# Woven (Winograd) gate/up groups extended to the second FFN section, with the corner sums of the following quads pass moved into the Vector engine's weave

A Trainium2 kernel in raw Bass, reviewed for correctness before it was run.

## The reference

~~~python
import math
import jax, jax.numpy as jnp
from jax import lax
import numpy as np
D_MODEL = 1024
BATCH = 1
SEQ = 512
DEPTH = 2
MEM_LEN = 256
N_EVEN = (DEPTH + 1) // 2
N_ODD = DEPTH // 2
MIX_WIDTH = D_MODEL
EPS = 1e-6
Q_BLOCK = 128
HGRN_DIM = 128
HGRN_WIDTH = MIX_WIDTH // 2
HGRN_HEADS = HGRN_WIDTH // HGRN_DIM
HGRN_CHUNK = 64
DIFF_WIDTH = MIX_WIDTH - HGRN_WIDTH
DIFF_HEADS = 4
DIFF_V_DIM = DIFF_WIDTH // DIFF_HEADS
DIFF_QK_DIM = DIFF_V_DIM // 2
FOX_WIDTH = MIX_WIDTH // 2
FOX_HEADS = 8
FOX_DIM = FOX_WIDTH // FOX_HEADS
CONV_CH = MIX_WIDTH - FOX_WIDTH
CONV_WIDTH = 31
XATTN_HEADS = 4
XATTN_DIM = D_MODEL // XATTN_HEADS
D_FF = 2816
EVEN_IN = 4 * HGRN_WIDTH + 3 * DIFF_WIDTH
EVEN_SPLITS = [HGRN_WIDTH, 2 * HGRN_WIDTH, 3 * HGRN_WIDTH, 4 * HGRN_WIDTH,
               4 * HGRN_WIDTH + DIFF_WIDTH, 4 * HGRN_WIDTH + 2 * DIFF_WIDTH]
ODD_IN = 3 * FOX_WIDTH + FOX_HEADS + 2 * CONV_CH
ODD_SPLITS = [FOX_WIDTH, 2 * FOX_WIDTH, 3 * FOX_WIDTH, 3 * FOX_WIDTH + FOX_HEADS,
              3 * FOX_WIDTH + FOX_HEADS + CONV_CH]
kernel_name = "hybrid_hgrn2_diffattn_fox_conformer_trunk"
def rms_norm(x, g):
    xf = x.astype(jnp.float32)
    y = xf * lax.rsqrt(jnp.mean(xf * xf, axis=-1, keepdims=True) + EPS)
    return (y * g.astype(jnp.float32)).astype(x.dtype)
def layer_norm(x, g, b):
    xf = x.astype(jnp.float32)
    mu = jnp.mean(xf, axis=-1, keepdims=True)
    var = jnp.mean(jnp.square(xf - mu), axis=-1, keepdims=True)
    y = (xf - mu) * lax.rsqrt(var + EPS) * g.astype(jnp.float32) + b.astype(jnp.float32)
    return y.astype(x.dtype)
def swiglu(x, w_gate, w_up, w_down):
    return (jax.nn.silu(x @ w_gate) * (x @ w_up)) @ w_down
def to_heads(t, n_heads):
    b, s, _ = t.shape
    return t.reshape(b, s, n_heads, -1).transpose(0, 2, 1, 3)
def from_heads(t):
    b, n, s, d = t.shape
    return t.transpose(0, 2, 1, 3).reshape(b, s, n * d)
def alibi_slopes(n):
    return jnp.asarray(2.0 ** (-8.0 * np.arange(1, n + 1) / n), jnp.float32)
def causal_block_attention(q, k, v, bias_fn):
    seq = q.shape[2]
    scale = q.shape[-1] ** -0.5
    outs = []
    for blk in range(seq // Q_BLOCK):
        q0, q1 = blk * Q_BLOCK, (blk + 1) * Q_BLOCK
        logits = jnp.einsum('bgtd,bgsd->bgts', q[:, :, q0:q1], k[:, :, :q1]).astype(jnp.float32) * scale
        logits = logits + bias_fn(q0, q1)
        t_pos = jnp.arange(q0, q1)[:, None]
        s_pos = jnp.arange(q1)[None, :]
        logits = jnp.where(s_pos <= t_pos, logits, -jnp.inf)
        p = jax.nn.softmax(logits, axis=-1).astype(v.dtype)
        outs.append(jnp.einsum('bgts,bgsv->bgtv', p, v[:, :, :q1]))
    return jnp.concatenate(outs, axis=2)
def hgrn2_mixer(q, f_logit, inp, gate, lb, norm_g):
    f32 = jnp.float32
    bsz, seq, _ = q.shape
    lbh = jnp.maximum(lb.astype(f32), 0.0).reshape(HGRN_HEADS, 1, HGRN_DIM)
    z = to_heads(f_logit.astype(f32), HGRN_HEADS)
    logf = jnp.logaddexp(jnp.log(lbh), jnp.log1p(-lbh) + jax.nn.log_sigmoid(z))
    k = -jnp.expm1(logf)
    qh = to_heads(q.astype(f32), HGRN_HEADS)
    vh = to_heads(inp.astype(f32), HGRN_HEADS)
    nc = seq // HGRN_CHUNK
    def chunks(t):
        return t.reshape(bsz, HGRN_HEADS, nc, HGRN_CHUNK, -1).transpose(2, 0, 1, 3, 4)
    causal = jnp.tril(jnp.ones((HGRN_CHUNK, HGRN_CHUNK), bool))[:, :, None]
    def step(state, xs):
        qc, kc, vc, lfc = xs
        b = jnp.cumsum(lfc, axis=-2)
        decay = jnp.exp(jnp.where(causal, b[..., :, None, :] - b[..., None, :, :], -jnp.inf))
        scores = jnp.einsum('bhtd,bhsd,bhtsd->bhts', qc, kc, decay)
        o = (jnp.einsum('bhts,bhsv->bhtv', scores, vc)
             + jnp.einsum('bhtd,bhdv->bhtv', qc * jnp.exp(b), state))
        b_end = b[..., -1:, :]
        state = (jnp.exp(b_end)[..., 0, :, None] * state
                 + jnp.einsum('bhsd,bhsv->bhdv', kc * jnp.exp(b_end - b), vc))
        return state, o
    s0 = jnp.zeros((bsz, HGRN_HEADS, HGRN_DIM, HGRN_DIM), f32)
    _, o = lax.scan(step, s0, (chunks(qh), chunks(k), chunks(vh), chunks(logf)))
    o = o.transpose(1, 0, 3, 2, 4).reshape(bsz, seq, HGRN_HEADS, HGRN_DIM)
    o = rms_norm(o, norm_g.reshape(HGRN_HEADS, HGRN_DIM))
    o = o.reshape(bsz, seq, HGRN_WIDTH) * jax.nn.silu(gate.astype(f32))
    return o.astype(q.dtype)
def diff_attention(q, k, v, lam_p, norm_g, layer_idx):
    f32 = jnp.float32
    bsz, seq, _ = q.shape
    def split_maps(t):
        return t.reshape(bsz, seq, 2 * DIFF_HEADS, DIFF_QK_DIM).transpose(0, 2, 1, 3)
    vh = jnp.repeat(to_heads(v, DIFF_HEADS), 2, axis=1)
    slopes = jnp.repeat(alibi_slopes(DIFF_HEADS), 2)
    def alibi(q0, q1):
        t_pos = jnp.arange(q0, q1, dtype=f32)[:, None]
        s_pos = jnp.arange(q1, dtype=f32)[None, :]
        return -slopes[None, :, None, None] * (t_pos - s_pos)
    o = causal_block_attention(split_maps(q), split_maps(k), vh, alibi)
    o = o.reshape(bsz, DIFF_HEADS, 2, seq, DIFF_V_DIM).astype(f32)
    lam_init = 0.8 - 0.6 * math.exp(-0.3 * layer_idx)
    lp = lam_p.astype(f32)
    lam = jnp.exp(jnp.sum(lp[0] * lp[1])) - jnp.exp(jnp.sum(lp[2] * lp[3])) + lam_init
    o = o[:, :, 0] - lam * o[:, :, 1]
    o = rms_norm(o.transpose(0, 2, 1, 3), norm_g.reshape(DIFF_HEADS, DIFF_V_DIM)) * (1.0 - lam_init)
    return o.reshape(bsz, seq, DIFF_WIDTH).astype(q.dtype)
def even_mixer(hn, w_in, w_out, lb, hgrn_g, lam_p, diff_g, layer_idx):
    proj = hn @ w_in
    a_q, a_f, a_i, a_g, b_q, b_k, b_v = jnp.split(proj, EVEN_SPLITS, axis=-1)
    ya = hgrn2_mixer(a_q, a_f, a_i, a_g, lb, hgrn_g)
    yb = diff_attention(b_q, b_k, b_v, lam_p, diff_g, layer_idx)
    return jnp.concatenate([ya, yb], axis=-1) @ w_out
def odd_mixer(hn, w_in, w_out, f_bias, conv_w, conv_b, ln_g, ln_b):
    f32 = jnp.float32
    proj = hn @ w_in
    c_q, c_k, c_v, c_f, d_a, d_g = jnp.split(proj, ODD_SPLITS, axis=-1)
    logf = jax.nn.log_sigmoid(c_f.astype(f32) + f_bias.astype(f32))
    cum_f = jnp.cumsum(logf, axis=1).transpose(0, 2, 1)
    def forget_bias(q0, q1):
        return cum_f[:, :, q0:q1, None] - cum_f[:, :, None, :q1]
    yc = from_heads(causal_block_attention(to_heads(c_q, FOX_HEADS), to_heads(c_k, FOX_HEADS),
                                           to_heads(c_v, FOX_HEADS), forget_bias))
    u = d_a * jax.nn.sigmoid(d_g)
    conv = lax.conv_general_dilated(u, conv_w[:, None, :].astype(u.dtype), window_strides=(1,),
                                    padding=[(CONV_WIDTH - 1, 0)],
                                    dimension_numbers=('NWC', 'WIO', 'NWC'),
                                    feature_group_count=CONV_CH) + conv_b.astype(u.dtype)
    yd = jax.nn.silu(layer_norm(conv, ln_g, ln_b))
    return jnp.concatenate([yc.astype(hn.dtype), yd.astype(hn.dtype)], axis=-1) @ w_out
def cross_attention(hn, mem, mem_g, w_q, w_kv, w_o):
    q = to_heads(hn @ w_q, XATTN_HEADS)
    k, v = jnp.split(rms_norm(mem, mem_g) @ w_kv, 2, axis=-1)
    kh, vh = to_heads(k, XATTN_HEADS), to_heads(v, XATTN_HEADS)
    logits = jnp.einsum('bhtd,bhsd->bhts', q, kh).astype(jnp.float32) * (XATTN_DIM ** -0.5)
    p = jax.nn.softmax(logits, axis=-1).astype(vh.dtype)
    return from_heads(jnp.einsum('bhts,bhsv->bhtv', p, vh)) @ w_o
def setup_inputs(seed: int = 0) -> dict:
    key = jax.random.key(seed)
    ks = jax.random.split(key, 32)
    f32 = jnp.float32
    def nrm(k, shape, scale):
        return scale * jax.random.normal(k, shape, f32)
    def gain(k, shape):
        return 1.0 + 0.02 * jax.random.normal(k, shape, f32)
    return {
        "x": nrm(ks[0], (BATCH, SEQ, D_MODEL), 1.0),
        "mem": nrm(ks[1], (BATCH, MEM_LEN, D_MODEL), 1.0),
        "ffn_norm_pre": gain(ks[2], (DEPTH, 2, D_MODEL)),
        "ffn_norm_post": gain(ks[3], (DEPTH, 2, D_MODEL)),
        "ffn_w_gate": nrm(ks[4], (DEPTH, 2, D_MODEL, D_FF), D_MODEL ** -0.5),
        "ffn_w_up": nrm(ks[5], (DEPTH, 2, D_MODEL, D_FF), D_MODEL ** -0.5),
        "ffn_w_down": nrm(ks[6], (DEPTH, 2, D_FF, D_MODEL), D_FF ** -0.5),
        "mix_norm_pre": gain(ks[7], (DEPTH, D_MODEL)),
        "mix_norm_post": gain(ks[8], (DEPTH, D_MODEL)),
        "even_w_in": nrm(ks[9], (N_EVEN, D_MODEL, EVEN_IN), D_MODEL ** -0.5),
        "even_w_out": nrm(ks[10], (N_EVEN, MIX_WIDTH, D_MODEL), MIX_WIDTH ** -0.5),
        "hgrn_lb_logits": nrm(ks[11], (N_EVEN, HGRN_WIDTH), 0.5),
        "hgrn_norm_g": gain(ks[12], (N_EVEN, HGRN_WIDTH)),
        "diff_lambda": nrm(ks[13], (N_EVEN, 4, DIFF_QK_DIM), 0.1),
        "diff_norm_g": gain(ks[14], (N_EVEN, DIFF_WIDTH)),
        "odd_w_in": nrm(ks[15], (N_ODD, D_MODEL, ODD_IN), D_MODEL ** -0.5),
        "odd_w_out": nrm(ks[16], (N_ODD, MIX_WIDTH, D_MODEL), MIX_WIDTH ** -0.5),
        "fox_f_bias": 2.0 + nrm(ks[17], (N_ODD, FOX_HEADS), 0.1),
        "conv_w": nrm(ks[18], (N_ODD, CONV_WIDTH, CONV_CH), CONV_WIDTH ** -0.5),
        "conv_b": nrm(ks[19], (N_ODD, CONV_CH), 0.02),
        "conv_ln_g": gain(ks[20], (N_ODD, CONV_CH)),
        "conv_ln_b": nrm(ks[21], (N_ODD, CONV_CH), 0.02),
        "xattn_norm_pre": gain(ks[22], (DEPTH, D_MODEL)),
        "xattn_norm_post": gain(ks[23], (DEPTH, D_MODEL)),
        "mem_norm_g": gain(ks[24], (DEPTH, D_MODEL)),
        "xattn_w_q": nrm(ks[25], (DEPTH, D_MODEL, D_MODEL), D_MODEL ** -0.5),
        "xattn_w_kv": nrm(ks[26], (DEPTH, D_MODEL, 2 * D_MODEL), D_MODEL ** -0.5),
        "xattn_w_o": nrm(ks[27], (DEPTH, D_MODEL, D_MODEL), D_MODEL ** -0.5),
    }
def reference(x, mem, ffn_norm_pre, ffn_norm_post, ffn_w_gate, ffn_w_up, ffn_w_down,
              mix_norm_pre, mix_norm_post,
              even_w_in, even_w_out, hgrn_lb_logits, hgrn_norm_g, diff_lambda, diff_norm_g,
              odd_w_in, odd_w_out, fox_f_bias, conv_w, conv_b, conv_ln_g, conv_ln_b,
              xattn_norm_pre, xattn_norm_post, mem_norm_g, xattn_w_q, xattn_w_kv, xattn_w_o):
    lb_all = jnp.cumsum(jax.nn.softmax(hgrn_lb_logits.astype(jnp.float32), axis=0), axis=0)
    lb_all = lb_all - lb_all[0]
    def half_ffn(h, l, j):
        y = swiglu(rms_norm(h, ffn_norm_pre[l, j]), ffn_w_gate[l, j], ffn_w_up[l, j], ffn_w_down[l, j])
        return h + 0.5 * rms_norm(y, ffn_norm_post[l, j])
    h = x
    for l in range(DEPTH):
        h = half_ffn(h, l, 0)
        hn = rms_norm(h, mix_norm_pre[l])
        if l % 2 == 0:
            e = l // 2
            y = even_mixer(hn, even_w_in[e], even_w_out[e], lb_all[e], hgrn_norm_g[e],
                           diff_lambda[e], diff_norm_g[e], l)
        else:
            o = l // 2
            y = odd_mixer(hn, odd_w_in[o], odd_w_out[o], fox_f_bias[o], conv_w[o], conv_b[o],
                          conv_ln_g[o], conv_ln_b[o])
        h = h + rms_norm(y, mix_norm_post[l])
        y = cross_attention(rms_norm(h, xattn_norm_pre[l]), mem, mem_norm_g[l],
                            xattn_w_q[l], xattn_w_kv[l], xattn_w_o[l])
        h = h + rms_norm(y, xattn_norm_post[l])
        h = half_ffn(h, l, 1)
    return h
_drawn_inputs = setup_inputs
def setup_inputs(seed=0):
    import zlib
    import numpy as np
    out = dict(_drawn_inputs(seed))
    spreads = {}
    factors = {'ffn_norm_post': 3.301,
     'mix_norm_post': 3.229,
     'hgrn_norm_g': 6.443,
     'diff_lambda': 5.752,
     'diff_norm_g': 4.855,
     'fox_f_bias': 64.0,
     'conv_b': 4.166,
     'conv_ln_g': 32.907,
     'conv_ln_b': 32.947,
     'xattn_norm_pre': 3.721,
     'xattn_norm_post': 3.747}
    for name, (base, spread) in spreads.items():
        noise = np.random.default_rng([zlib.crc32(name.encode()), seed]).standard_normal(out[name].shape)
        drawn = base * np.exp(spread * noise) if base else spread * noise
        out[name] = __import__('jax').numpy.asarray(drawn.astype(out[name].dtype))
    for name, factor in factors.items():
        out[name] = (out[name] * factor).astype(out[name].dtype)
    return out
~~~

## The kernel before

This version passed the check below.

Parts that the change does not touch are left out, as marked.

~~~python
import math
from collections import Counter
import numpy as np
import concourse.bass as bass
from concourse import mybir
D = 1024
SEQ = 512
MEM = 256
FF = 2816
DEPTH = 2
assert (DEPTH + 1) // 2 == 1
P = 128
KT = D // P
TT = SEQ // P
MT = MEM // P
EPS = 1e-6
KV_GROUPS = 2 * D // 256
GC = 512
PK = 2
RAW_SLOTS = 4
SPLIT_SLOTS = 4
LOOKAHEAD = 3
HEAD = 128
HALF = SEQ // 2
FOX_HEADS = 8
CONV_W = 31
CONV_T = 4
FF_GROUPS = ((0, 3), (3, 3), (6, 5))
QUADS = 3
N_FF = FF // 256
MID_SLOTS = QUADS
S1, S2, S3, S4, A12, A22, A11 = range(7)
WOVEN = (6, 7, 8, 9, 10)
WOVEN_UNITS = ("B11", "T1", "T2", "B21", "T3", "B22", "T4")
WOVEN_SUMS = ("T1", "T2", "T3", "T4")
WOVEN_CORNERS = ("B11", "B12", "B22", "B21")
WOVEN_BY_DMA = ("B11", "B21")
NEG = -1e30
FFN_PRE, MIX_PRE, X_PRE = 0, 32, 48
MEM_G, HGRN_G, DIFF_G, CONV_B, LN_G, LN_B, CONV_TAPS = 64, 80, 84, 88, 92, 96, 100
N_VEC = CONV_TAPS + CONV_W * CONV_T
def quad_units():
    early, late = range(QUADS - 1), QUADS - 1
    out = [(name, q) for name in ("T1", "B11", "B21") for q in early]
    out += [("B11", late), ("B21", late), ("T1", late)]
    return out + [(name, q) for name in ("T2", "B22", "T3", "T4") for q in range(QUADS)]
def quad_pieces():
    units = quad_units()
    corners, sums = units[:3 * QUADS], units[3 * QUADS:]
    return [part[n:n + 2] for part in (corners, sums) for n in range(0, len(part), 2)]
def piece_of(unit):
    return unit // 2 if unit < 3 * QUADS else (3 * QUADS + 1) // 2 + (unit - 3 * QUADS) // 2
def stages():
    out = []
    def ffn(l, j):
        for n, (_, ng) in enumerate(FF_GROUPS):
            out.append(("gate_up", l, (j, n), ng, KT // PK))
            if n < len(FF_GROUPS) - 1:
                out.append(("quads", l, (j, n), 1, len(quad_pieces())))
            else:
                out.append(("down", l, (j, n), 2, ng))
    for l in range(DEPTH):
        ffn(l, 0)
        out.append(("even_in", l, None, 7, 4) if l % 2 == 0 else ("odd_in", l, None, 6, 4))
        late = l % 2
        out.append(("kv", l, None, KV_GROUPS - late, 2))
        out.append(("mix_out", l, "late_kv" if late else None, 2, 4))
        out.append(("xq", l, None, 2, 4))
        out.append(("xo", l, None, 2, 4))
        ffn(l, 1)
    return out
EVEN_COLS = [("a_f", 512), ("a_q", 0), ("a_g", 1536), ("a_i", 1024), ("b_q", 2048), ("b_k", 2560), ("b_v", 3072)]
ODD_COLS = [("d_g", 2056), ("c_f", 1536), ("d_a", 1544), ("c_q", 0), ("c_k", 512), ("c_v", 1024)]
TOKEN_MAJOR = ("a_i", "b_v", "c_v")
LEVELS = [64, 32, 16, 8, 4, 2, 1]
CROSS = [(1, 0), (2, 1), (3, 2), (2, 0), (3, 1), (3, 0)]
CROSS_SLOT = [0, 2, 1, 3]
O_BANK = [6, 7, 4, 5]
def build(nc, A, out, h_kept, mem_kept):
    f32, f32r, bf16, i8 = mybir.dt.float32, mybir.dt.float32r, mybir.dt.bfloat16, mybir.dt.int8
    ALU, ACT, AX = mybir.AluOpType, mybir.ActivationFunctionType, mybir.AxisListType
    MUL, ADD, SUB = ALU.mult, ALU.add, ALU.subtract
    LAM_INIT = 0.8 - 0.6 * math.exp(-0.3 * 0)
    FLOAT = 4
    top = [(int(nc.sbuf_base) + 511) // 512 * 512]
    def place(name, shape, dt=f32, at=None, size=FLOAT):
        n = (int(np.prod(shape[1:])) * size + 31) // 32 * 32
        if at is None:
            at = top[0]
            top[0] += n
        assert at + n <= nc.sbuf_usable_end, (name, at + n - nc.sbuf_usable_end)
        return nc.alloc_sbuf_tensor_at(name, shape, dt, offset=at)
    NB = 4 * SEQ
# ... lines 94 to 156 left out
    MID = MID_SLOTS * 7 * HALF
# ... lines 158 to 184 left out
    UN = CONV_T * (U0 + SEQ)
# ... lines 186 to 210 left out
    PS = nc.alloc_psum_tensor("ps", [P, 8, 512], f32)
# ... lines 212 to 216 left out
    def sem(name):
        return nc.alloc_semaphore(name)
# ... lines 219 to 265 left out
    STAGES = stages()
    R21, R22, R11, R12 = range(4)
    S_HELD_IN = [R22, R11, R21, R12]
    S_MADE = [0, 2, 1, 3]
    S_HIGH_AT = [6, 7, 8, 9]
    low_part = lambda n: lo_aside[:, lo_by_dma[n][1]] if n in lo_by_dma and lo_by_dma[n][1] < 2 else wlo[:, n % SPLIT_SLOTS]
    s_low = lambda s: s_lo_early[:, s] if s < 3 else s_lo_last[:]
    SQUARES_AT = [5, 9, 13]
    SPREAD_AT = [1, 2, 3, 4, 6, 10, 14]
    SCALED_AT = [n + 2 for n in SPREAD_AT]
    HI_AT = [n + 1 for n in SCALED_AT[:4]]
    ADDED = 4
    TOKENS = [slice(0, HALF), slice(HALF, SEQ)]
    KV_PIECES = 2 * KV_GROUPS
    MEAN_AT = 14
    FOX_KV_AT = [0, 1, 2, 4, 5, 6, 8, 9, 10, 11, 12, 13, 14, 15]
    A_GROUPS = 4
# ... lines 283 to 288 left out
    def woven(kind, l, arg, g):
        return scaled_rows(kind, l, arg) and FF_GROUPS[arg[1]][0] + g in WOVEN
    def group_pieces(kind, g, n, arg=None, l=0):
        return len(WOVEN_UNITS) if woven(kind, l, arg, g) else 1 if kind == "odd_in" and ODD_COLS[g][0] == "c_f" else \
# ... lines 293 to 309 left out
    def post_scale(kind):
        return 2.0 if kind == "down" else 1.0
    def opens_scaled(n_stage):
        return n_stage + 1 < len(STAGES) and STAGES[n_stage + 1][0] == "gate_up"
    def opens(n_stage):
        return n_stage + 1 < len(STAGES)
    def tile(t):
        return slice(t * P, (t + 1) * P)
    def columns(g):
        return slice(g * GC, (g + 1) * GC)
    raw_of, raw_split, passes = [], [], []
    sum_at, lo_by_dma, woven_base, woven_group = {}, {}, [], {}
    for n_stage, (kind, l, arg, ng, n) in enumerate(STAGES):
        if kind != "quads":
            for g in range(ng):
# ... lines 325 to 337 left out
                for i, name in enumerate(WOVEN_BY_DMA):
                    lo_by_dma[unit[name]] = len(woven_base), i
                woven_group[n_stage, g] = len(woven_base)
                woven_base.append(base)
            continue
# ... lines 343 to 346 left out
    def woven_first_of(w):
        return w // len(WOVEN) * len(WOVEN)
    def await_lo(eng, n):
        if n in lo_by_dma:
# ... lines 351 to 355 left out
    def await_raw(eng, n):
        eng.wait_ge(raw_full[n % RAW_SLOTS], 32 * (n // RAW_SLOTS + 1))
    pass_of = {base: k for k, (base, _, _) in enumerate(passes)}
    units_at = {base + i: (k, units) for k, (base, _, _) in enumerate(passes) for i, units in enumerate(quad_pieces())}
    READS = ["P1", "P2", "P5", "P6", "P3a", "P3b", "P7a", "P7b", "P4a", "P4b"]
    COPIES = ["P1", "P5", "P6", "P4a", "P4b"]
    DONE = 13
# ... lines 363 to 377 left out
    SUMS = ["T1", "T2 early", "T3 early", "T4 early", "T2 late", "T3 late", "T4 late"]
    def sum_made(k, name, q):
        return len(SUMS) * k + 1 + SUMS.index(name if name == "T1" else name + (" late" if q == QUADS - 1 else " early"))
    def loaded_corners(k):
        return 16 * QUADS * (k + 1)
# ... lines 383 to 401 left out
    class Engine:
# ... lines 403 to 406 left out
        def run(self, ins, s=None, n=1):
            s = self.chain if s is None else s
            self.made[s.name] += n
            ins.then_inc(s, n)
# ... lines 411 to 427 left out
    def _(sp):
# ... lines 429 to 519 left out
        piece = ended = loads = 0
        for n_stage, (kind, l, arg, ng, np_) in enumerate(STAGES):
            first_piece = piece
            if kind == "gate_up":
                j, n = arg
                g0 = FF_GROUPS[n][0]
                after = piece + stage_pieces(kind, l, arg, ng, np_)
                for g in range(ng):
                    for kp in range(4):
# ... lines 529 to 539 left out
                        loads += 1
                        if piece and after in pass_of and g == (2 if n == 0 else 1) and kp < 3:
                            load_corners(pass_of[after], l, j, (kp,))
                        if scaled_rows(kind, l, arg) and n == 0 and (g, kp) == (1, 1):
                            keep_h()
                    if g == ng - 1 and not piece:
                        load_corners(0, l, j)
                piece = after
                continue
            if kind == "quads":
# ... lines 550 to 556 left out
            for g in range(ng):
                for n_piece in range(group_pieces(kind, g, np_, arg)):
                    late = arg == "late_kv" and g == 0
                    kp = (0, 1, 0, 1, 2, 3)[n_piece] if late else n_piece
                    if late and n_piece in (2, 3):
                        src = four_rows(A["xattn_w_kv"][l], 4 * kp, (KV_GROUPS - 1) * 256)
                    elif kind == "down":
# ... lines 564 to 580 left out
            if ends_sublayer(kind, arg):
# ... lines 582 to 587 left out
                ended += 1
                if opens_scaled(n_stage):
                    _, l_next, (j_next, _), _, _ = STAGES[n_stage + 1]
                    sp.dma_start(pre_gain[:], A["ffn_norm_pre"][l_next, j_next:j_next + 1].broadcast_to([P, D])).then_inc(pre_gain_loaded, 16)
        assert piece == total_pieces
# ... lines 593 to 598 left out
    def _(pool):
        E = Engine(pool, pool_step)
# ... lines 601 to 621 left out
        def make_tables():
# ... lines 623 to 648 left out
            E.run(g.tensor_copy(level_mask[:, len(LEVELS), :], ident[:]), tables_ready)
        for n_stage, (kind, l, arg, ng, np_) in enumerate(STAGES):
            base_piece = E.piece
            for n in range(base_piece, base_piece + stage_pieces(kind, l, arg, ng, np_)):
# ... lines 653 to 666 left out
            elif kind == "odd_in":
# ... lines 668 to 676 left out
                E.seen[ring_squared.name] += CONV_T
            elif ends_sublayer(kind, arg) and opens_scaled(n_stage):
                power(1, 0)
                input_power(0)
# ... lines 681 to 690 left out
    def _(act):
        E = Engine(act, scalar_step)
        a = nc.scalar.activation
        def split(n):
            slot = n % SPLIT_SLOTS
            if raw_of[n] is None:
                split_units(n, slot)
                return
# ... lines 699 to 707 left out
            gains = piece_gain[n]
            if gains is None:
                a(flat(whi[:, slot]), flat(raw[:, from_slot]), ACT.Copy).then_inc(hi_made, 1)
                return
# ... lines 712 to 760 left out
        def square_tile(kind, bank, t, done):
# ... lines 762 to 765 left out
            square_result(kind, bank, t, 1)
        def close_sublayer(kind, n, n_stage):
            first, second = 4 * (E.group % 2), 4 * ((E.group + 1) % 2)
            done = E.piece + SPLIT_SLOTS
# ... lines 770 to 779 left out
            def next_h(t):
                E.await_(h_ready)
                act.wait_ge(h_squared, E.made[h_squared.name])
                square_h(t, h_scratch[:])
            if not opens(n_stage):
                for t in range(TT):
                    square_tile(kind, second, t, done + n)
# ... lines 787 to 880 left out
        def attention(n_steps, n_blocks, o_copy, exponents, probsT, meanwhile=None, kv_layer=None, started=False,
# ... lines 882 to 884 left out
            for i in range(n_steps + 2):
# ... lines 886 to 905 left out
                if i >= TT + 2 and (i - TT - 2) % TT == 0 and (i - TT - 2) // TT < y_parts:
                    E.own()
                    input_hi((i - TT - 2) // TT)
                if meanwhile is not None:
                    meanwhile(i)
            if kv_layer is not None:
                E.piece += len(kv_at)
        r = 0
# ... lines 914 to 953 left out
        def sums_high(step):
# ... lines 955 to 962 left out
            E.run(a(s_hi[:, s], corner_sums[:, S_HELD_IN[s]], ACT.Copy), s_hi_ready)
        def weave(w, group, mids, held_mid):
            base, bank = woven_base[w], 4 * (group % 2)
            x_out, z_out = [PS[:, b, :].rearrange("p (f n) -> p f n", f=2) for b in (bank, bank + 2)]
# ... lines 967 to 970 left out
            split_next()
            if held_mid is not None:
                plain, g, held = held_mid
                if plain:
                    plain_high(g, held)
                else:
# ... lines 977 to 980 left out
            split_next()
            if held_mid is not None and not plain:
                sums_of_blocks_high(g, sums)
            keep(1, c22[:], z_out)
# ... lines 985 to 995 left out
        mids = sums = 0
        for n_stage, (kind, l, arg, ng, np_) in enumerate(STAGES):
            base_piece = E.piece
            early = from_h(kind, arg)
            if kind == "kv":
                continue
            if kind == "gate_up":
                held_mid = None
                for g in range(ng):
                    if woven(kind, l, arg, g):
                        mids += 1
                        weave(woven_group[n_stage, g], E.group + g, mids, held_mid)
                    else:
                        for kp in range(4):
# ... lines 1010 to 1015 left out
                        mids += 1
                    held_mid = None
                    if woven(kind, l, arg, g):
                        if g + 1 < ng and woven(kind, l, arg, g + 1):
                            held_mid = (arg[1] == len(FF_GROUPS) - 1, g, mids)
                            sums += arg[1] < len(FF_GROUPS) - 1
                            continue
# ... lines 1023 to 1044 left out
            if kind == "quads":
                k = pass_of[base_piece - 2]
                def copy(name):
                    if opening(k):
                        src, dst, done = product_at(k, name, E.group)
                        if done is None:
                            act.wait_ge(pieces_used, passes[k][0] + len(quad_pieces()) + SPLIT_SLOTS)
                        else:
# ... lines 1053 to 1070 left out
            for g in range(straight(kind, ng)):
                bank = 4 * (E.group % 2)
                if ends_sublayer(kind, arg) and g == 1:
                    close_sublayer(kind, np_, n_stage)
                    continue
                for kp in range(3 if arg == "late_kv" else 0, group_pieces(kind, g, np_, arg, l)):
# ... lines 1077 to 1236 left out
    def _(dve):
        E = Engine(dve, vector_step)
        v = nc.vector
        def split(n):
            slot = n % SPLIT_SLOTS
            if raw_of[n] is None:
                dve.wait_ge(hi_made, n + 1)
                k, units = units_at[n]
# ... lines 1245 to 1250 left out
            if n in lo_by_dma:
                return
            if gains is None:
                dve.wait_ge(hi_made, n + 1)
                v.tensor_tensor(flat(wlo[:, slot]), flat(raw[:, from_slot]), flat(whi[:, slot]).bitcast(f32),
# ... lines 1256 to 1297 left out
        def input_lo(k, src=None):
            E.await_(xhi_ready)
            E.run(v.tensor_tensor(xlo[:, k, :], y[:, k, :] if src is None else src, xhi[:, k, :].bitcast(f32), SUB),
                  xlo_ready)
        def open_lo(t, bank, bs=(0, 1)):
# ... lines 1303 to 1321 left out
        def reads_of(k, group):
            def read(name):
                src, dst, done = product_at(k, name, group)
                if done is None:
                    dve.wait_ge(pieces_used, passes[k][0] + len(quad_pieces()) + SPLIT_SLOTS)
                else:
# ... lines 1328 to 1333 left out
            return lambda name: None if opening(k) and name in COPIES else read(name)
        late = QUADS - 1
        def t1_sums(k):
            dve.wait_ge(w11_loaded, loaded_corners(k))
            dve.wait_ge(w12_loaded, loaded_corners(k))
            E.run(v.tensor_tensor(flat(w12[:]), flat(w12[:]), flat(w11[:]), SUB), combined)
        def t2_sums(k, q0, n):
            base, first_raw, _ = passes[k]
            at_raw = first_raw + q0 // 2
# ... lines 1343 to 1345 left out
            E.run(v.tensor_tensor(w12[:, q0:q0 + n, :], raw[:, at_raw % RAW_SLOTS, 0:n, :], w12[:, q0:q0 + n, :], SUB), combined)
        def t3_sums(k, q0, n):
            await_lo(dve, passes[k][0] + piece_of(quad_units().index(("B11", q0 + n - 1))))
            dve.wait_ge(combined, sum_made(k, "T2", q0))
            E.run(v.tensor_tensor(w11[:, q0:q0 + n, :], w12[:, q0:q0 + n, :], w11[:, q0:q0 + n, :], SUB), combined)
        def t4_sums(k, q0, n):
            await_lo(dve, passes[k][0] + piece_of(quad_units().index(("B21", q0 + n - 1))))
            E.run(v.tensor_tensor(w21[:, q0:q0 + n, :], w21[:, q0:q0 + n, :], w12[:, q0:q0 + n, :], SUB), combined)
        def quads(k):
            read = reads_of(k, E.group)
            def release():
                E.release_banks()
                E.group += 1
            t2_sums(k, late, 1)
            split_next()
            read("P1")
            split_next()
            read("P2")
            read("P5")
            t3_sums(k, late, 1)
            split_next()
            t4_sums(k, late, 1)
            split_next()
            read("P6")
# ... lines 1370 to 1383 left out
            release()
        def close_sublayer(kind, n, n_stage):
            first, second = 4 * (E.group % 2), 4 * ((E.group + 1) % 2)
            done = E.piece + SPLIT_SLOTS
# ... lines 1388 to 1423 left out
            def update(t, made, parts=1):
                dve.wait_ge(*made)
                if t == 0 and kind == "down" and scaled_rows("gate_up", *STAGES[n_stage][1:3]):
                    E.await_(h_back, 32)
                E.await_(rstd_ready)
# ... lines 1429 to 1454 left out
            if kind != "down":
                E.seen[tile_done.name] += TT - 1
            if not opens(n_stage):
                update(0, take(0))
                update(1, take(1))
# ... lines 1460 to 1465 left out
            def row_variance(t):
                E.await_(h_squared)
                E.run(v.tensor_scalar(var_in[:, t:t + 1], h_squares[:, t:t + 1], EPS, None, ADD), input_var_ready)
            if opens_scaled(n_stage):
                update(0, take(0))
                gain_rows(0)
# ... lines 1472 to 1535 left out
        def attention(n_steps, maximum, normalize, differential, meanwhile=None, with_kv=False, started=False,
                      kv_at=range(KV_PIECES), y_parts=0, recip_first=False):
            for i in range(2 if started else 0, n_steps + 1):
# ... lines 1539 to 1542 left out
                if i >= 1 and not recip_first:
                    normalize(i - 1)
                if meanwhile is not None:
                    meanwhile(i)
                for done in (0, 1) if started and i == 2 else (i - 1,):
# ... lines 1548 to 1617 left out
            v.tensor_tensor(plain_lo[:, 2 * g:2 * g + 2, :], paired(mid[:, 4:8, :]),
                            plain_hi[:, 2 * g:2 * g + 2, :].bitcast(f32), SUB).then_inc(mid_lo_ready, 2)
        def block_sums(mids):
            dve.wait_ge(product_ready, mids)
            a12, a22, a11, a21 = [mid[:, 4 + n, :] for n in range(4)]
            E.run(v.tensor_tensor(mid[:, S1, :], a21, a22, ADD))
            first_sum = E.last
            E.run(v.tensor_tensor(mid[:, S3, :], a11, a21, SUB))
            dve.wait_ge(*first_sum)
            E.run(v.tensor_tensor(mid[:, S2, :], mid[:, S1, :], a11, SUB))
            E.own()
            v.tensor_tensor(mid[:, S4, :], a12, mid[:, S2, :], SUB).then_inc(sums_ready, 1)
        def block_low(g, mids):
            dve.wait_ge(mid_hi_ready, 2 * mids - 1)
            v.tensor_tensor(mid_lo[:, g, 4:7, :], mid[:, 4:7, :], mid_hi[:, g, 4:7, :].bitcast(f32),
                            SUB).then_inc(mid_lo_ready, 1)
        def sums_of_blocks_low(g, mids):
            dve.wait_ge(mid_hi_ready, 2 * mids)
            v.tensor_tensor(mid_lo[:, g, 0:4, :], mid[:, 0:4, :], mid_hi[:, g, 0:4, :].bitcast(f32),
                            SUB).then_inc(mid_lo_ready, 1)
        def token_sums(step):
            def whole(r, k0, half):
                E.run(v.tensor_tensor(corner_sums[:, r], token_half(xhi, k0, half).bitcast(f32),
                                      token_half(xlo, k0, half).bitcast(f32), ADD))
            def combine(dst, x, y, op):
                E.own()
                E.run(v.tensor_tensor(corner_sums[:, dst], corner_sums[:, x], corner_sums[:, y], op), s_made)
            def low(s):
                E.await_(s_hi_ready)
                E.run(v.tensor_tensor(s_low(s), corner_sums[:, S_HELD_IN[s]], s_hi[:, s].bitcast(f32), SUB), s_lo_ready)
            if step == 4:
                whole(R21, 0, 1)
                whole(R22, 4, 1)
                combine(R22, R21, R22, ADD)
            if step == 5:
                whole(R11, 0, 0)
                combine(R21, R11, R21, SUB)
            if step == 6:
                dve.wait_ge(s_made, E.made[s_made.name])
                E.run(v.tensor_tensor(corner_sums[:, R11], corner_sums[:, R22], corner_sums[:, R11], SUB), s_made)
                whole(R12, 4, 0)
            if step == 7:
                combine(R12, R12, R11, SUB)
            if 7 <= step <= 10:
                low(S_MADE[step - 7])
        def weave(w, group, mids, held_mid):
            base, bank = woven_base[w], 4 * (group % 2)
            x_out, y_out, z_out = [PS[:, bank + b, :].rearrange("p (f n) -> p f n", f=2) for b in range(3)]
            u12 = halves_of(mid[:, 4:8, :], 0)
            c21 = halves_of(mid[:, 4:8, :], 1)
            def unit_done(name):
                dve.wait_ge(pieces_used, base + WOVEN_UNITS.index(name) + 1 + SPLIT_SLOTS)
            if held_mid is not None:
                plain, g, held = held_mid
                if not plain:
                    block_sums(held)
            split_next()
            if held_mid is not None:
                if plain:
                    plain_low(g, held)
                else:
                    block_low(g, held)
            split_next()
            if held_mid is not None and not plain:
                sums_of_blocks_low(g, held)
            split_next()
            split_next()
            dve.wait_ge(product_kept, 3 * w + 1)
            unit_done("B21")
            v.tensor_tensor(c11[:], y_out, c11[:], ADD).then_inc(c11_ready, 1)
            split_next()
            dve.wait_ge(product_kept, 3 * w + 2)
            unit_done("T3")
            v.tensor_tensor(c22[:], x_out, c22[:], ADD).then_inc(c22_ready, 1)
            split_next()
            dve.wait_ge(product_kept, 3 * w + 3)
            unit_done("B22")
            E.run(v.tensor_tensor(c12[:], z_out, c12[:], ADD))
            E.own()
            if mids > 1:
                dve.wait_ge(mid_lo_ready, 2 * (mids - 1))
            dve.wait_ge(c11_silu, w + 1)
            v.tensor_tensor(u12, c11[:], c12[:], MUL)
            split_next()
            dve.wait_ge(gate_silu, mids).then_inc(bank_free[bank // 4], 1)
            dve.wait_ge(c22_ready, w + 1)
            v.tensor_tensor(c21, c21, c22[:], MUL).then_inc(product_ready, 1)
        mids = 0
        for n_stage, (kind, l, arg, ng, np_) in enumerate(STAGES):
            base_piece = E.piece
            stats = from_h(kind, arg)
            other = 4 * ((E.group + 1) % 2)
            rows = scaled_rows(kind, l, arg)
            if kind == "gate_up":
                after = base_piece + stage_pieces(kind, l, arg, ng, np_)
                held_mid = None
                for g in range(ng):
                    bank = 4 * (E.group % 2)
                    plain = arg[1] == len(FF_GROUPS) - 1
                    if woven(kind, l, arg, g):
                        mids += 1
                        weave(woven_group[n_stage, g], E.group, mids, held_mid)
                    for kp in range(0 if woven(kind, l, arg, g) else 4):
                        if stats and g == 0 and kp == 0:
                            E.piece += 1
                        else:
                            split_next()
                        if rows and arg[1] == 0:
                            token_sums(4 * g + kp)
                        if g == ng - 1 and after in pass_of:
                            k = pass_of[after]
                            if kp == 0:
                                t1_sums(k)
                            if kp == 1:
                                t2_sums(k, 0, late)
                            if kp == 2:
                                t3_sums(k, 0, late)
                            if kp == 3:
                                t4_sums(k, 0, late)
                        if base_piece == 0 and (g, kp) == (0, 1):
                            copy_rest(other + 2)
                            split_rstd()
                        if stats and not rows and (g, kp) == (0, 2):
                            input_spread(other)
                        if base_piece == 0 and (g, kp) == (1, 0):
                            memory_scale()
                        if base_piece == 0 and (g, kp) == (1, 3):
                            memory_copy(0)
                    if base_piece == 0 and g == 0:
                        memory_variance()
                    held_mid = None
                    if woven(kind, l, arg, g):
                        E.group += 1
                        if g + 1 < ng and woven(kind, l, arg, g + 1):
                            held_mid = (plain, g, mids)
                            continue
                        if plain:
                            plain_low(g, mids)
                        else:
                            block_sums(mids)
                            block_low(g, mids)
                            if g == ng - 1:
                                split_next()
                            sums_of_blocks_low(g, mids)
                        continue
                    E.group_done()
                    mids += 1
                    if mids > 1:
                        dve.wait_ge(mid_lo_ready, 2 * (mids - 1))
                    if rows:
                        dve.wait_ge(gate_silu, mids)
                        v.tensor_tensor(paired(mid[:, 4:8, :]), paired(mid[:, 4:8, :]), PS[:, bank + 2:bank + 4, :],
                                        MUL).then_inc(product_ready, 1)
                        dve.wait_ge(product_ready, mids).then_inc(bank_free[bank // 4], 1)
                    else:
                        rows_scale = rsb[:].unsqueeze(1).broadcast_to([P, 2, SEQ])
                        v.tensor_tensor(paired(mid[:, 4:8, :]), PS[:, bank:bank + 2, :], rows_scale,
                                        MUL).then_inc(gate_scaled, 1)
                        v.tensor_tensor(paired(mid[:, 0:4, :]), PS[:, bank + 2:bank + 4, :], rows_scale,
                                        MUL).then_inc(up_scaled, 1)
                        dve.wait_ge(up_scaled, mids).then_inc(bank_free[bank // 4], 1)
                        dve.wait_ge(gate_silu, mids)
                        v.tensor_tensor(mid[:, 4:8, :], mid[:, 4:8, :], mid[:, 0:4, :], MUL).then_inc(product_ready, 1)
                    if g == ng - 1 and not plain:
                        split_next()
                    E.group += 1
                    if plain:
                        plain_low(g, mids)
                        continue
                    block_sums(mids)
                    block_low(g, mids)
                    if g == ng - 1:
                        split_next()
                    sums_of_blocks_low(g, mids)
                E.last = (mid_lo_ready, 2 * mids)
                continue
            if kind == "quads":
                quads(pass_of[base_piece - 2])
                continue
            if kind == "kv":
# ... lines 1798 to 1800 left out
            for g in range(straight(kind, ng)):
                bank = 4 * (E.group % 2)
                name = column_name(kind, g)
                if ends_sublayer(kind, arg) and g == 1:
                    close_sublayer(kind, np_, n_stage)
                    continue
                for kp in range(3 if arg == "late_kv" else 0, group_pieces(kind, g, np_, arg, l)):
# ... lines 1808 to 1876 left out
                else:
                    E.group_done()
                    dst = {"a_f": a_b, "a_q": a_q, "a_g": a_g, "d_g": sg, "c_q": c_q, "c_k": c_k}.get(name)
                    dst = dst[:] if dst is not None else u[:, :, U0:] if name == "d_a" else \
                        x_q[l % 2][:, 4 * g:4 * g + 4, :]
                    scale = {"c_q": 0.125}.get(name, 0.0625 if kind == "xq" else None)
                    rows_scale = rsb[:].unsqueeze(1).broadcast_to([P, 4, SEQ]) if name != "d_a" else sg[:]
                    if scale is None:
                        E.run(v.tensor_tensor(dst, PS[:, bank:bank + 4, :], rows_scale, MUL), proj_ready)
                    elif kind == "xq" and g == 1:
# ... lines 1887 to 1903 left out
            if kind == "even_in":
# ... lines 1905 to 1927 left out
                def level_sub(n):
                    L = LEVELS[n]
# ... lines 1930 to 1937 left out
                def level_mul(n):
                    L = LEVELS[n]
# ... lines 1940 to 2023 left out
            if kind == "odd_in":
# ... lines 2025 to 2035 left out
                input_lo(3)
                assert next(conv_left, None) is None
                for c in range(1, CONV_T):
                    dve.wait_ge(ring_squared, KT + c + 1)
# ... lines 2040 to 2077 left out
    def _(pe):
        E = Engine(pe, None)
# ... lines 2080 to 2115 left out
        def input_spread(bank):
            E.await_(rstd_in_split)
            for t in range(TT):
                for part in (rstd_in_hi, rstd_in_lo):
                    last = mm(PS[:, bank, t * P:(t + 1) * P], part[:, t:t + 1].broadcast_to([P, P]), ident_r[:],
                              start=part is rstd_in_hi, stop=part is rstd_in_lo)
            E.run(last, spread_ready)
        def column_sums(bank, c0, tile, start, stop):
# ... lines 2124 to 2294 left out
        def attention(n_steps, scores, blocks, pv, buffers=fox_probs, meanwhile=None, kv_layer=None, kv_started=False,
# ... lines 2296 to 2299 left out
            for i in range(n_steps):
# ... lines 2301 to 2308 left out
                if i + 2 < n_steps:
                    scores(i + 2)
                if meanwhile is not None:
                    meanwhile(i)
                if kv_layer is not None and i in kv_at and (i > 0 or not kv_started):
                    kv_piece(kv_layer, E.piece, kv_at.index(i))
                pe.wait_ge(probsT_copied, c0 + i + 1)
                n_banks = 1 if kv_layer is not None else 2
                if i >= n_banks:
                    pe.wait_ge(o_copied, o0 + i + 1 - n_banks)
                E.run(pv(i, PS[:, 6 + i % n_banks, :]), o_ready)
            if kv_layer is not None:
                E.piece += len(kv_at)
                E.await_(kv_copied)
# ... lines 2323 to 2346 left out
        def forget_gates(slot, bank):
# ... lines 2348 to 2351 left out
            return last
        def weave(w, bank):
            base, x, y, z = woven_base[w], bank, bank + 1, bank + 2
            if E.made["s_used"] == 0 or w == woven_first_of(w):
# ... lines 2356 to 2384 left out
        T = nc.tensor.transpose
# ... lines 2386 to 2405 left out
        mids, ended = 0, False
        for n_stage, (kind, l, arg, ng, np_) in enumerate(STAGES):
            stats = from_h(kind, arg)
            if kind == "kv":
# ... lines 2410 to 2415 left out
            if kind == "gate_up":
# ... lines 2417 to 2426 left out
                for q in range(ng):
# ... lines 2428 to 2435 left out
                    elif woven(kind, l, arg, q):
                        weave(woven_group[n_stage, q], 4 * (E.group % 2))
                        E.piece += len(WOVEN_UNITS)
                        E.group += 1
# ... lines 2440 to 2444 left out
            if kind == "quads":
                quads(pass_of[E.piece], mid_number(l, arg[0], FF_GROUPS[arg[1]][0]))
                continue
            if kind == "down":
                m0 = mid_number(l, arg[0], FF_GROUPS[arg[1]][0])
            for g in range(straight(kind, ng)):
# ... lines 2451 to 2460 left out
                if ends_sublayer(kind, arg) and g == 1:
                    if arg == "late_kv":
                        E.await_(kv_copied)
                    if kind == "down":
                        last_group(bank, n_kp, plain_hi, plain_lo,
                                   lambda kp: pe.wait_ge(mid_lo_ready, 2 * (m0 + kp + 1)), opens(n_stage), opens_scaled(n_stage))
                    else:
                        last_group(bank, n_kp, xhi, xlo, lambda kp: pe.wait_ge(xlo_ready, x_ready + 2 * kp + 2),
                                   opens(n_stage), opens_scaled(n_stage))
                    ended = True
                    continue
                if kind == "mix_out" and l % 2 == 1 and g == 0:
                    E.await_(conv_centred, CONV_T)
                late = arg == "late_kv" and g == 0
                for n_piece in range(n_kp):
                    kp = (0, 1, 0, 1, 2, 3)[n_piece] if late else n_piece
                    if late and n_piece in (2, 3):
                        if n_piece == 2:
                            spread(other + 2)
# ... lines 2480 to 2704 left out
INPUTS = ["x", "mem", "ffn_norm_pre", "ffn_norm_post", "ffn_w_gate", "ffn_w_up", "ffn_w_down",
# ... lines 2706 to 2708 left out
def kernel(**inputs):
# ... lines 2710 to 2713 left out
    for name in INPUTS:
        a = np.ascontiguousarray(inputs[name])
        arrays[name + "_dram"] = a
        tensors[name] = nc.dram_tensor(name + "_dram", a.shape, mybir.dt.from_np(a.dtype), kind="ExternalInput").ap()
    out = nc.dram_tensor("out_dram", (1, SEQ, D), mybir.dt.float32, kind="ExternalOutput").ap()
    h_kept = nc.dram_tensor("h_kept", (SEQ, D), mybir.dt.float32).ap()
    mem_kept = nc.dram_tensor("mem_kept", (D, MEM), mybir.dt.float32).ap()
# ... lines 2721 to 2724 left out
~~~

## The change

The seven-product weave for gate and up, so far used only for FFN groups 6 to 10, now also covers groups 3, 4 and 5. That saves PE work in the scaled-row sublayers. Group 5 is followed by a quads pass, so the Vector engine's weave takes a `next_pass` argument and issues T1 to T4 for that pass's early corners between its own splits. One extra `split_next()` after the last woven group keeps the two-piece lead that `quads(pass_of[base_piece - 2])` expects.

~~~diff
--- before.py
+++ after.py
@@ -29,9 +29,9 @@
 QUADS = 3
 N_FF = FF // 256
 MID_SLOTS = QUADS
 S1, S2, S3, S4, A12, A22, A11 = range(7)
-WOVEN = (6, 7, 8, 9, 10)
+WOVEN = (3, 4, 5, 6, 7, 8, 9, 10)
 WOVEN_UNITS = ("B11", "T1", "T2", "B21", "T3", "B22", "T4")
 WOVEN_SUMS = ("T1", "T2", "T3", "T4")
 WOVEN_CORNERS = ("B11", "B12", "B22", "B21")
 WOVEN_BY_DMA = ("B11", "B21")
@@ -1659,9 +1659,9 @@
             if step == 7:
                 combine(R12, R12, R11, SUB)
             if 7 <= step <= 10:
                 low(S_MADE[step - 7])
-        def weave(w, group, mids, held_mid):
+        def weave(w, group, mids, held_mid, next_pass):
             base, bank = woven_base[w], 4 * (group % 2)
             x_out, y_out, z_out = [PS[:, bank + b, :].rearrange("p (f n) -> p f n", f=2) for b in range(3)]
             u12 = halves_of(mid[:, 4:8, :], 0)
             c21 = halves_of(mid[:, 4:8, :], 1)
@@ -1676,8 +1676,10 @@
                 if plain:
                     plain_low(g, held)
                 else:
                     block_low(g, held)
+            if next_pass is not None:
+                t1_sums(next_pass)
             split_next()
             if held_mid is not None and not plain:
                 sums_of_blocks_low(g, held)
             split_next()
@@ -1685,12 +1687,16 @@
             dve.wait_ge(product_kept, 3 * w + 1)
             unit_done("B21")
             v.tensor_tensor(c11[:], y_out, c11[:], ADD).then_inc(c11_ready, 1)
             split_next()
+            if next_pass is not None:
+                t2_sums(next_pass, 0, late)
             dve.wait_ge(product_kept, 3 * w + 2)
             unit_done("T3")
             v.tensor_tensor(c22[:], x_out, c22[:], ADD).then_inc(c22_ready, 1)
             split_next()
+            if next_pass is not None:
+                t3_sums(next_pass, 0, late)
             dve.wait_ge(product_kept, 3 * w + 3)
             unit_done("B22")
             E.run(v.tensor_tensor(c12[:], z_out, c12[:], ADD))
             E.own()
@@ -1698,8 +1704,10 @@
                 dve.wait_ge(mid_lo_ready, 2 * (mids - 1))
             dve.wait_ge(c11_silu, w + 1)
             v.tensor_tensor(u12, c11[:], c12[:], MUL)
             split_next()
+            if next_pass is not None:
+                t4_sums(next_pass, 0, late)
             dve.wait_ge(gate_silu, mids).then_inc(bank_free[bank // 4], 1)
             dve.wait_ge(c22_ready, w + 1)
             v.tensor_tensor(c21, c21, c22[:], MUL).then_inc(product_ready, 1)
         mids = 0
@@ -1715,9 +1723,9 @@
                     bank = 4 * (E.group % 2)
                     plain = arg[1] == len(FF_GROUPS) - 1
                     if woven(kind, l, arg, g):
                         mids += 1
-                        weave(woven_group[n_stage, g], E.group, mids, held_mid)
+                        weave(woven_group[n_stage, g], E.group, mids, held_mid, pass_of.get(after) if g == ng - 1 else None)
                     for kp in range(0 if woven(kind, l, arg, g) else 4):
                         if stats and g == 0 and kp == 0:
                             E.piece += 1
                         else:
@@ -1746,8 +1754,10 @@
                     if base_piece == 0 and g == 0:
                         memory_variance()
                     held_mid = None
                     if woven(kind, l, arg, g):
+                        if g == ng - 1 and not plain:
+                            split_next()
                         E.group += 1
                         if g + 1 < ng and woven(kind, l, arg, g + 1):
                             held_mid = (plain, g, mids)
                             continue
~~~

## The check

The check is the build for the chip, then a run in the instruction-level simulator with its race detector on. The run must end, and the outputs must be finite and agree with the reference within bounds. The ways it can end:

A. it passes
B. a data race: two accesses to the same memory (SBUF, PSUM or DRAM) that nothing orders, a PSUM bank conflict among them
C. a semaphore race: a wait that different increments can meet, or an increment or clear that is not ordered with a wait and can change what the wait sees
D. deadlock or hang: instructions wait on each other for ever, whether the build finds the cycle, the simulator stops, or the run times out
E. NaN or inf turns up in an output or on the way
F. wrong values: finite, but they differ from the reference by more than the check allows
G. a read of memory that was never written or still holds another tile's data, or an access out of bounds
H. the build refuses the kernel: no space, an operand or instruction that the hardware rules do not allow, or a check of the builder such as low-precision accumulation
I. the chip stops the program with an error

## The review, before the run

The new situations are a woven group followed by a quads pass, a held block that is not plain, and weaves that run while corners load.

**Piece counts, DVE.** `weave` makes seven `split_next()` calls, equal to `len(WOVEN_UNITS)`. After the last group come the added call and the existing one under `if g == ng - 1`. `E.piece` is then pass base + 2, so `pass_of[base_piece - 2]` resolves. For section 2, `after` is the base of `down`, so `pass_of.get(after)` is None. Pass 0 is handled by `is not None`.

**Order of the corner sums.** The old placement only makes sense if splits run `LOOKAHEAD = 3` pieces ahead: kp 1, 2, 3 split pass pieces 0, 1, 2 (T1, B11, B21 early).
- In the weave, with group base b, calls 1–4 split b+3 to b+6, and calls 5, 6, 7 split pass pieces 0, 1, 2.
- T1 is formed after call 2, before call 5 needs it.
- T2 overwrites `w12` after call 5, T3 overwrites `w11` after call 6, and T4 overwrites `w21` after call 7.
- This is the old relation. The `combined` order is still T1, T2, T3, T4, as `sum_made` counts.

**Deadlock.**
- `t2_sums` needs the pass's first raw, four raws after the last group's B11, so in the same slot. All units of that group are split by call 4, so SP can refill it.
- `t3_sums` waits through `await_lo` for pass piece 1. Its split slot was last used by T3, and `unit_done("T3")` was awaited just before.
- `t4_sums` needs the slot of B22, and `unit_done("B22")` came before `c12`.
- ACT's visible needs from DVE (`c11_ready`, old mids' low parts) come before those waits.
- `t1_sums` needs corners that SP queues at g == 1, before the raws of g == 2.

**Held blocks that are not plain.** `block_sums(held)` waits for `product_ready`. `block_low` and `sums_of_blocks_low` wait for `2 * mids - 1` and `2 * mids`. `u12` waits for `mid_lo_ready >= 2 * (mids - 1)`, and one block gives exactly two increments. ACT's weave already has `sums_of_blocks_high(g, sums)`, with `sums` counted when a block is held. The first quads pieces use only q 0 and 1, whose mids are finished inside the weave of g = 2.

**Same-engine hazards.** `E.run(... c12 ...)` followed by `E.own()` still waits on the right instruction, since `E.run` resets the last event after `t3_sums`. After `t4_sums`, the product carries its own increment.

**Banks.** Each weave raises `bank_free` once, like a plain group. The reads of x, y and z are complete by then.

**Token sums.** They are made in section 0 (steps 4 to 10) and already had to survive until section 2, so section 1 may read them. `woven_first_of` uses `len(WOVEN)`, now 8, and eight groups are woven per scaled sublayer.

**Raw ring.** Each woven group still uses four raws. Woven followed by another kind of raw already occurs before `down`, and quads followed by woven already occurs before section 2.

**Numerics.** The same weave already runs in section 2, and the feature layout of `mid[:, 4:8]` is shared. Added rounding should be small.

**Least trusted.** Two places are not visible.
- The first is placement. `w11`, `w12` and `w21` are now live during weaves. If `lo_aside`, `c11`, `c12` or `c22` shared their space, which sat idle in section 2, the corner loads would race.
- The second is ACT's end of a woven group that is not plain. It must make two `split_next()` calls, or the build fails on `pass_of`. ACT's code after the held branch appears shared with the ordinary path, and the non-plain branches suggest this use was planned.

Chances: A 62%, B 12%, C 2%, D 9%, E 1%, F 4%, G 4%, H 5%, I 1%.
Forecast: A.

## The result

The version passed the check. It also gave the right result on a Trainium2 chip.

## An earlier try

An earlier version of this change deadlocked:

~~~text
DeadlockException: Deadlock detected!
simulate(): machine quiescent with 6 timeline(s) still parked — deadlock:
  core 0 I-15667: parked on SemWait { wait: SyncWait { sync_type: semaphore, id: 128, ant_name: Some("c22_ready"), wait_mode: sem_ge_imm, wait_value: Some(3), wait_reg: None }, receive_overhead_ns: 12 }
  core 0 I-1600: parked on SemWait { wait: SyncWait { sync_type: semaphore, id: 116, ant_name: Some("negated"), wait_mode: sem_ge_imm, wait_value: Some(7), wait_reg: None }, receive_overhead_ns: 8 }
  core 0 I-3157: parked on SemWait { wait: SyncWait { sync_type: semaphore, id: 126, ant_name: Some("c11_ready"), wait_mode: sem_ge_imm, wait_value: Some(3), wait_reg: None }, receive_overhead_ns: 8 }
  core 0 I-3159: parked on DeviceAcquire { device: Engine { engine: Activation, component: WAIT_STAGE }, role: OTHER, parts: DeviceParts { mask: 65535, mode: 0 } }
  core 0 I-6979: parked on SemWait { wait: SyncWait { sync_type: semaphore, id: 112, ant_name: Some("lo_made"), wait_mode: sem_ge_imm, wait_value: Some(187), wait_reg: None }, receive_overhead_ns: 11 }
[cut]
~~~

From that version to this one:

~~~diff
--- before.py
+++ after.py
@@ -1677,31 +1677,31 @@
                     plain_low(g, held)
                 else:
                     block_low(g, held)
             if next_pass is not None:
                 t1_sums(next_pass)
             split_next()
             if held_mid is not None and not plain:
                 sums_of_blocks_low(g, held)
             split_next()
-            if next_pass is not None:
-                t2_sums(next_pass, 0, late)
-            split_next()
-            if next_pass is not None:
-                t3_sums(next_pass, 0, late)
+            split_next()
             dve.wait_ge(product_kept, 3 * w + 1)
             unit_done("B21")
             v.tensor_tensor(c11[:], y_out, c11[:], ADD).then_inc(c11_ready, 1)
             split_next()
+            if next_pass is not None:
+                t2_sums(next_pass, 0, late)
             dve.wait_ge(product_kept, 3 * w + 2)
             unit_done("T3")
             v.tensor_tensor(c22[:], x_out, c22[:], ADD).then_inc(c22_ready, 1)
             split_next()
+            if next_pass is not None:
+                t3_sums(next_pass, 0, late)
             dve.wait_ge(product_kept, 3 * w + 3)
             unit_done("B22")
             E.run(v.tensor_tensor(c12[:], z_out, c12[:], ADD))
             E.own()
             if mids > 1:
                 dve.wait_ge(mid_lo_ready, 2 * (mids - 1))
             dve.wait_ge(c11_silu, w + 1)
             v.tensor_tensor(u12, c11[:], c12[:], MUL)
             split_next()
~~~

## Which parts matter

Each of these was run through the same check:

- the change without its part at lines 33 to 33 (from `WOVEN = (6, 7, 8, 9, 10)`) of the kernel before: passed the check
- the change without its part at lines 1680 to 1689 (from `split_next()`) of the kernel before: deadlocked ("DeadlockException: Deadlock detected! / simulate(): machine quiescent with 7 timeline(s) still parked — deadlock: /   core 0 I-15646: parked on SemWait { wait: SyncWait { sync_type: semaphore, id: 128, ant_name: Some("c22_ready"), wait_mode: sem_ge_imm, wait_value: Some(3), wait_reg: None }, receive_overhead_ns: 12 }")

## Why

**Where T2 and T3 stand decides it.** The quads pass changes `w12`, `w11` and `w21` in place, so each sum after T1 must wait until the unit it replaces has been split. For T3 this is printed: `await_lo(dve, passes[k][0] + piece_of(quad_units().index(("B11", q0 + n - 1))))`. With `q0 = 0` and `n = late = 2` the unit is ("B11", 1), index 3 of `quad_units()`, so pass piece 1. T4 asks for ("B21", 1), index 5, piece 2. T2's own wait is among the lines left out.

The Vector engine makes those low parts itself. `split_next` is not printed, but `LOOKAHEAD = 3` and the old places (T1 after kp 0, T2 after kp 1, T3 after kp 2, T4 after kp 3 of a four-piece group) agree on splitting three pieces ahead. In a seven-piece weave with base b, calls 1 to 4 split b+3 to b+6, and calls 5, 6 and 7 split pass pieces 0, 1 and 2. The final order is T1 before call 2, T2 after call 5, T3 after call 6 and T4 after call 7, so T3 and T4 wait for pieces already split, and T2 stands after the split of the T1 piece it overwrites.

**The earlier try.** Its Vector order was call 3, T2, call 4, T3, the `c11` addition, call 5, the `c22` addition, call 6. T3, the waiter, stands first. Call 6, which makes pass piece 1, stands later on the same engine, so the engine waits for itself. T2 may have stopped even earlier.

The dump agrees. `c11_ready` rises once per weave. Section 0 has no woven group, so the value 3 belongs to group 5, the first weave with a `next_pass`. The `c11` addition follows T3 there, and `c11_ready` and `c22_ready` are both parked at 3. The engine and piece behind the parked `lo_made` line are not counted out here.

**The run without the part at lines 1680 to 1689.** That part holds the T1 and T2 insertions. Without them, nothing in the weave raises `combined` for T1 or T2. Yet `t3_sums` waits for `sum_made(k, "T2", q0)`, which no later line on its engine can supply before it. A parked `c22_ready` of 3 suggests the stop came sooner. Call 5 stands before the `c22` addition and splits the T1 piece, for which the Scalar engine must first make the high part. Its wait for T1 is left out.

**Split slots.** Piece b+7 reuses the slot of b+3 (B21), b+8 that of T3, b+9 that of B22. `unit_done("B21")`, `unit_done("T3")` and `unit_done("B22")` stand before calls 5, 6 and 7 in turn, so for their slots those calls need no unit that lies behind the Vector engine's own later work.

**Two pieces ahead into quads.** `quads(pass_of[base_piece - 2])` needs two extra splits after the last group. The added `if g == ng - 1 and not plain:` supplies one and the existing line before `sums_of_blocks_low` the other. With only one, the key would be the pass base minus 1, which is no key of `pass_of`, and the build would stop (not run).

**Same-engine reads.** The VectorE page on DVE perf modes says that program order alone does not make a read after a write safe. `t3_sums` waits on `combined` for T2, T4 comes after T3, and `E.run` on `c12` is followed by `E.own()`.

**WOVEN.** With the old tuple restored the rest passed: no woven group then precedes a quads pass, so the new lines are never emitted.

**Not settled.** The memory placement, the Scalar engine's ending of a woven group that is not plain, and the raw-slot bookkeeping are left out; only the passing check and the chip run speak for them. T2 and T3 moved together, and which of them stopped first is not worked out here. The numeric margin is not shown.

## On a chip

A simulator pass is not a chip run, so what the chip does is a separate question; the PSUM page says that the hardware neither arbitrates nor stalls a bank collision. Here a Trainium2 run also gave the right result.

## The review in hindsight

The forecast was right. The deciding step was "The old placement only makes sense if splits run `LOOKAHEAD = 3` pieces ahead", followed by mapping calls 5, 6 and 7 to pass pieces 0, 1 and 2. That is exactly the relation the earlier try broke, and the review closed it from code before any run. It also matched two of the three `unit_done` waits, those for T3 and B22, to the reused split slots.

One detail is wrong: "T1 is formed after call 2". In the diff `t1_sums(next_pass)` stands after the first `split_next()` and before the second. This does no harm, because T1 still stands before call 5, which splits it.

"so SP can refill it" leaned on slot bookkeeping that is not printed. The review named placement and the Scalar engine's ending as its open points, and the run bore both out.

## What to carry to other kernels

When work is moved from a short loop into a longer one that runs ahead by a fixed number of pieces, recount which call makes each piece, and put every in-place update after the call that makes the part it waits for. An engine whose wait can be met only by its own later instruction deadlocks however the other engines behave, as the earlier try did. If later waits use a cumulative count, leaving out one of the early increments can also stop the kernel, so move the whole series together.
